# Indexer scoring reworked to handle two heads per query block as a pair, with half-height low-part matmuls

A Trainium2 kernel in raw Bass, reviewed for correctness before it was run.

## The reference

~~~python
import math
import jax, jax.numpy as jnp
from jax import lax
import numpy as np
D_MODEL = 2048
BATCH = 1
SEQ = 1024
DEPTH = 1
MIX_WIDTH = D_MODEL
LRU_WIDTH = MIX_WIDTH // 2
LRU_BLOCKS = 8
LRU_BLOCK_DIM = LRU_WIDTH // LRU_BLOCKS
CONV_WIDTH = 4
LRU_C = 8.0
ATT_WIDTH = MIX_WIDTH - LRU_WIDTH
ATT_HEADS = 8
HEAD_DIM = ATT_WIDTH // ATT_HEADS
KV_LATENT = 256
IDX_HEADS = 16
IDX_DIM = 64
INDEX_TOPK = 256
Q_BLOCK = 128
REL_BUCKETS = 32
REL_MAX_DIST = 128
EPS = 1e-6
IN_SIZES = (
    LRU_WIDTH,
    LRU_WIDTH,
    ATT_HEADS * HEAD_DIM,
    KV_LATENT,
    ATT_WIDTH,
    IDX_HEADS * IDX_DIM,
    IDX_DIM,
    IDX_HEADS,
)
IN_COLS = sum(IN_SIZES)
IN_SPLITS = tuple(int(v) for v in np.cumsum(IN_SIZES)[:-1])
kernel_name = "hymba_rglru_dsa_hybrid"
def _rmsnorm(x, g):
    x32 = x.astype(jnp.float32)
    y = x32 * lax.rsqrt(jnp.mean(x32 * x32, axis=-1, keepdims=True) + EPS)
    return (y * g.astype(jnp.float32)).astype(x.dtype)
def _layernorm(x, g, b):
    x32 = x.astype(jnp.float32)
    mu = jnp.mean(x32, axis=-1, keepdims=True)
    var = jnp.mean(jnp.square(x32 - mu), axis=-1, keepdims=True)
    y = (x32 - mu) * lax.rsqrt(var + EPS)
    return (y * g.astype(jnp.float32) + b.astype(jnp.float32)).astype(x.dtype)
def _t5_bucket(dist):
    n = jnp.maximum(dist, 0)
    max_exact = REL_BUCKETS // 2
    nf = jnp.maximum(n, 1).astype(jnp.float32)
    large = max_exact + (jnp.log(nf / max_exact) / math.log(REL_MAX_DIST / max_exact)
                         * (REL_BUCKETS - max_exact)).astype(jnp.int32)
    large = jnp.minimum(large, REL_BUCKETS - 1)
    return jnp.where(n < max_exact, n, large)
def _lru_combine(left, right):
    a1, b1 = left
    a2, b2 = right
    return a1 * a2, a2 * b1 + b2
def _rglru_branch(xa, conv_w, conv_b, wa, ba, wx, bx, lam):
    B, S, W = xa.shape
    xp = jnp.pad(xa, ((0, 0), (CONV_WIDTH - 1, 0), (0, 0)))
    xc = conv_b + sum(xp[:, j:j + S] * conv_w[j] for j in range(CONV_WIDTH))
    xb = xc.reshape(B, S, LRU_BLOCKS, LRU_BLOCK_DIM)
    r = jax.nn.sigmoid(jnp.einsum('bsgi,gij->bsgj', xb, wa).reshape(B, S, W) + ba)
    i = jax.nn.sigmoid(jnp.einsum('bsgi,gij->bsgj', xb, wx).reshape(B, S, W) + bx)
    log_a = -LRU_C * r.astype(jnp.float32) * jax.nn.softplus(-lam.astype(jnp.float32))
    a = jnp.exp(log_a)
    mult = jnp.sqrt(-jnp.expm1(2.0 * log_a))
    mult = jnp.where((jnp.arange(S) == 0)[None, :, None], 1.0, mult)
    bvals = mult * (i * xc).astype(jnp.float32)
    _, h = lax.associative_scan(_lru_combine, (a, bvals), axis=1)
    return h.astype(xa.dtype)
def _dsa_branch(q, ckv, qi, ki, wi, ckv_norm_g, ik_g, ik_b, w_uk, w_uv, rel_bias):
    B, S, _ = q.shape
    topk = min(INDEX_TOPK, S // 4)
    nblk = S // Q_BLOCK
    neg = jnp.finfo(jnp.float32).min
    q = q.reshape(B, S, ATT_HEADS, HEAD_DIM)
    q_abs = jnp.einsum('bshd,hdc->bshc', q, w_uk)
    c = _rmsnorm(ckv, ckv_norm_g)
    qi = qi.reshape(B, S, IDX_HEADS, IDX_DIM)
    ki = _layernorm(ki, ik_g, ik_b)
    wi = wi * (IDX_HEADS ** -0.5 * IDX_DIM ** -0.5)
    pos = jnp.arange(S, dtype=jnp.int32)
    def to_blocks(t):
        return jnp.moveaxis(t.reshape((B, nblk, Q_BLOCK) + t.shape[2:]), 1, 0)
    def block_fn(args):
        qa_b, qi_b, wi_b, pos_b = args
        s_idx = jnp.einsum('bqhd,bsd->bqhs', qi_b, ki).astype(jnp.float32)
        score = jnp.einsum('bqhs,bqh->bqs', jax.nn.relu(s_idx), wi_b.astype(jnp.float32))
        causal = pos[None, None, :] <= pos_b[None, :, None]
        score = jnp.where(causal, score, neg)
        _, sel = lax.top_k(score, topk)
        c_sel = jax.vmap(lambda cb, ib: cb[ib])(c, sel)
        logits = jnp.einsum('bqhc,bqkc->bqhk', qa_b, c_sel).astype(jnp.float32) * (HEAD_DIM ** -0.5)
        dist = pos_b[None, :, None] - sel
        bias = rel_bias[_t5_bucket(dist)].astype(jnp.float32)
        logits = logits + jnp.moveaxis(bias, -1, 2)
        logits = jnp.where((dist >= 0)[:, :, None, :], logits, neg)
        p = jax.nn.softmax(logits, axis=-1).astype(c.dtype)
        return jnp.einsum('bqhk,bqkc->bqhc', p, c_sel)
    o = lax.map(block_fn, (to_blocks(q_abs), to_blocks(qi), to_blocks(wi), pos.reshape(nblk, Q_BLOCK)))
    o = jnp.moveaxis(o, 0, 1).reshape(B, S, ATT_HEADS, KV_LATENT)
    out = jnp.einsum('bshc,hcd->bshd', o, w_uv)
    return out.reshape(B, S, ATT_WIDTH)
def setup_inputs(seed: int = 0) -> dict:
    key = jax.random.key(seed)
    ks = jax.random.split(key, 20)
    f32 = jnp.float32
    nrm = lambda k, shape, scale: jax.random.normal(k, shape, f32) * scale
    a0 = jax.random.uniform(ks[9], (DEPTH, LRU_WIDTH), f32, 0.9, 0.999)
    s0 = a0 ** (1.0 / LRU_C)
    lam = jnp.log(s0) - jnp.log1p(-s0)
    return {
        "x": nrm(ks[0], (BATCH, SEQ, D_MODEL), 1.0),
        "norm_g": 1.0 + nrm(ks[1], (DEPTH, D_MODEL), 0.02),
        "w_in": nrm(ks[2], (DEPTH, D_MODEL, IN_COLS), D_MODEL ** -0.5),
        "conv_w": nrm(ks[3], (DEPTH, CONV_WIDTH, LRU_WIDTH), CONV_WIDTH ** -0.5),
        "conv_b": nrm(ks[4], (DEPTH, LRU_WIDTH), 0.01),
        "lru_wa": nrm(ks[5], (DEPTH, LRU_BLOCKS, LRU_BLOCK_DIM, LRU_BLOCK_DIM), LRU_BLOCK_DIM ** -0.5),
        "lru_ba": nrm(ks[6], (DEPTH, LRU_WIDTH), 0.01),
        "lru_wx": nrm(ks[7], (DEPTH, LRU_BLOCKS, LRU_BLOCK_DIM, LRU_BLOCK_DIM), LRU_BLOCK_DIM ** -0.5),
        "lru_bx": nrm(ks[8], (DEPTH, LRU_WIDTH), 0.01),
        "lru_lambda": lam,
        "ckv_norm_g": 1.0 + nrm(ks[10], (DEPTH, KV_LATENT), 0.02),
        "idx_k_norm_g": 1.0 + nrm(ks[11], (DEPTH, IDX_DIM), 0.02),
        "idx_k_norm_b": nrm(ks[12], (DEPTH, IDX_DIM), 0.01),
        "w_uk": nrm(ks[13], (DEPTH, ATT_HEADS, HEAD_DIM, KV_LATENT), HEAD_DIM ** -0.5),
        "w_uv": nrm(ks[14], (DEPTH, ATT_HEADS, KV_LATENT, HEAD_DIM), KV_LATENT ** -0.5),
        "w_out": nrm(ks[15], (DEPTH, MIX_WIDTH, D_MODEL), MIX_WIDTH ** -0.5),
        "rel_bias": nrm(ks[16], (REL_BUCKETS, ATT_HEADS), 0.5),
        "final_norm_g": 1.0 + nrm(ks[17], (D_MODEL,), 0.02),
    }
def reference(x, norm_g, w_in, conv_w, conv_b, lru_wa, lru_ba, lru_wx, lru_bx, lru_lambda,
              ckv_norm_g, idx_k_norm_g, idx_k_norm_b, w_uk, w_uv, w_out, rel_bias, final_norm_g):
    for l in range(DEPTH):
        h = _rmsnorm(x, norm_g[l])
        proj = jnp.einsum('bsd,de->bse', h, w_in[l])
        xa, ga, q, ckv, gb, qi, ki, wi = jnp.split(proj, IN_SPLITS, axis=-1)
        ya = _rglru_branch(xa, conv_w[l], conv_b[l], lru_wa[l], lru_ba[l],
                           lru_wx[l], lru_bx[l], lru_lambda[l]) * jax.nn.silu(ga)
        yb = _dsa_branch(q, ckv, qi, ki, wi, ckv_norm_g[l], idx_k_norm_g[l], idx_k_norm_b[l],
                         w_uk[l], w_uv[l], rel_bias) * jax.nn.silu(gb)
        y = jnp.concatenate([ya, yb], axis=-1)
        x = x + jnp.einsum('bse,ed->bsd', y, w_out[l])
    return _rmsnorm(x, final_norm_g)
_drawn_inputs = setup_inputs
def setup_inputs(seed=0):
    import zlib
    import numpy as np
    out = dict(_drawn_inputs(seed))
    spreads = {}
    factors = {'norm_g': 4.841,
     'conv_b': 10.77,
     'lru_ba': 64.0,
     'lru_bx': 64.0,
     'ckv_norm_g': 8.0,
     'idx_k_norm_g': 8.0,
     'idx_k_norm_b': 8.0,
     'final_norm_g': 8.002}
    for name, (base, spread) in spreads.items():
        noise = np.random.default_rng([zlib.crc32(name.encode()), seed]).standard_normal(out[name].shape)
        drawn = base * np.exp(spread * noise) if base else spread * noise
        out[name] = __import__('jax').numpy.asarray(drawn.astype(out[name].dtype))
    for name, factor in factors.items():
        out[name] = (out[name] * factor).astype(out[name].dtype)
    return out
~~~

## The kernel before

This version passed the check below.

Parts that the change does not touch are left out, as marked.

~~~python
import math
from contextlib import ExitStack
import concourse.bass as bass
from concourse import mybir
F32 = mybir.dt.float32
F32R = mybir.dt.float32r
BF16 = mybir.dt.bfloat16
ALU = mybir.AluOpType
ACT = mybir.ActivationFunctionType
AX = mybir.AxisListType
ds = bass.ds
P = 128
D = 2048
S = 1024
KT = D // P
QB = S // P
LRU = 1024
G = LRU // P
CONV = 4
NH = 8
HD = 128
C = 256
CT = C // P
IH = 16
ID = 64
TOPK = 256
BUCKETS = 32
MAX_DIST = 128
EPS = 1e-6
NT = 512
COL_XA, COL_GA, COL_Q, COL_CKV, COL_GB, COL_QI, COL_KI = 0, 1024, 2048, 3072, 3328, 4352, 5376
KW = ID + IH
PIECES = 4
PK = KT // PIECES
T_KW, T_C, T_QI, T_LRU, T_ATT = 0, 1, 3, 11, 27
TILES = 43
PARS = (CONV + 4) * G + CT + 2
XB = 4
AHEAD = 3
FIRST_SCORED = TOPK // P
UNITS = 2 * (QB - FIRST_SCORED)
FULL = sum((q + 1) * P for q in range(QB))
OFF = [P * q * (q + 1) // 2 for q in range(QB)]
SCORED = FULL - OFF[FIRST_SCORED]
NEG = -3.0e38
TAKEN = -3.38e38
BIG = 1.0e30
ROUNDS = TOPK // 8
BR = 3 * P
OC = 512
OCH = D // OC
OPK = 2
OP = KT // OPK
HALF_T = 4
CHUNKS = 2 * OCH
# ... lines 56 to 72 left out
def layer(nc, a, out):
    x, w_in, w_out = a["x"][0], a["w_in"][0], a["w_out"][0]
    yl_d = nc.dram_tensor("y_lru_dram", [G, P, S], F32).ap()
    q_d = nc.dram_tensor("q_dram", [NH, P, S], F32).ap()
    gate_d = nc.dram_tensor("gate_dram", [NH, P, S], F32).ap()
    c_d = nc.dram_tensor("c_dram", [CT, P, S], F32).ap()
    wk_d = nc.dram_tensor("wuk_dram", [NH, P, CT, HD], F32).ap()
    bias_h = nc.dram_tensor("bias_rows", [NH, P * BR], F32)
    bias_d = bias_h.ap()
    ctx = ExitStack()
    with ctx:
        def sem(name):
            return ctx.enter_context(nc.semaphore(name))
        def alloc(stack):
            return lambda name, shape, dt=F32: stack.enter_context(nc.sbuf_tensor(name, shape, dt))
# ... lines 88 to 212 left out
        PS = [ctx.enter_context(nc.psum_tensor(f"ps{i}", [P, S], F32)) for i in range(4)]
        PJ, X = PS[0:2], PS[2:4]
        PROB_AT = [15 * P, 16 * P, 18 * P, 8 * P, 0, 15 * P, 8 * P, 0]
        prob = [prob_sb[:, PROB_AT[q]:PROB_AT[q] + (q + 1) * P] for q in range(QB)]
        LG = [PS[0][:, 0:NT], PS[0][:, NT:S], PS[1][:, 0:NT], PS[1][:, NT:S], PS[2], PS[0], PS[1], PS[2]]
        LAST = [3, 4, 4, 5, 5, 4, 3, 3]
# ... lines 219 to 337 left out
        def _(sp):
# ... lines 339 to 386 left out
            lru_loads(0)
            sp.wait_ge(ix_acc, 8 + 8 * UNITS)
            gate_loads(0)
            with sp.Fori(1, G) as g:
# ... lines 391 to 397 left out
            def att_stores(h):
                sp.wait_ge(pj_free[1], h + T_ATT // 2 + 2)
                sp.dma_start(q_d[ds(h, 1)].rearrange("o p s -> (o p) s"), av[:, :]).then_inc(q_st, 16)
                sp.wait_ge(pj_free[0], h + (T_ATT + 1) // 2 + 2)
                sp.dma_start(gate_d[ds(h, 1)].rearrange("o p s -> (o p) s"), rg[:, :]).then_inc(gate_st, 16)
            att_loads(0)
# ... lines 404 to 412 left out
            with sp.Fori(2, NH) as h:
                att_loads(h)
                att_stores(h - 1)
            def kv_loads(h, p, early=False):
                sp.wait_ge(wk_lo_s, h + 1)
                sp.dma_start(wk[:, :, :], wk_d[ds(h, 1)].rearrange("o p t d -> (o p) t d")).then_inc(kv_ld[p], 16)
# ... lines 419 to 552 left out
        def _(act):
            nc.scalar.sem_inc(ix_relu, 2)
            nc.scalar.sem_inc(pj_free[0], 1)
            nc.scalar.sem_inc(pj_free[1], 1)
            nc.scalar.sem_inc(p_cp, 4)
            nc.scalar.sem_inc(o_sq, 1)
# ... lines 559 to 562 left out
            step = Tally(act_step)
            done = lambda t: 4 * t + 8
            def square(i):
                act.wait_ge(x_in[i] if i < XB else x_rest[i - XB], 16)
                step.did(nc.scalar.activation(junk[:, :], xin[:, i % XB, :], ACT.Square,
                                              accum_out=stat[:, i % XB:i % XB + 1]))
# ... lines 569 to 603 left out
            act.wait_ge(w_used, done(0))
            nc.scalar.activation(kw_sb[:, :], PJ[0][0:KW, :], ACT.Copy).then_inc(pj_free[0], 1)
            high(2)
            act.wait_ge(w_used, done(1))
            nc.scalar.activation(c_sb[:, 0, :], PJ[1][:, :], ACT.Copy).then_inc(pj_free[1], 1)
            act.wait_ge(pj_free[1], 2)
            nc.scalar.activation(c_sq[:, 0, :], c_sb[:, 0, :], ACT.Square).then_inc(c_sq_s, 1)
            act.wait_ge(k_dev, 1)
            nc.scalar.activation(k_t[:, :], kw_sb[0:ID, :], ACT.Square).then_inc(k_sq, 1)
            high(3)
            act.wait_ge(w_used, done(2))
            nc.scalar.activation(c_sb[:, 1, :], PJ[0][:, :], ACT.Copy).then_inc(pj_free[0], 1)
            act.wait_ge(pj_free[0], 3)
            nc.scalar.activation(c_sq[:, 1, :], c_sb[:, 1, :], ACT.Square).then_inc(c_sq_s, 1)
            act.wait_ge(k_var, 1)
            nc.scalar.activation(k_t[:, :], X[1][0:ID, :], ACT.Sqrt, bias=eps[0:ID, :]).then_inc(k_sd, 1)
            act.wait_ge(k_nrm, 1)
            nc.scalar.activation(k_t[:, :], kw_sb[0:ID, :], ACT.Identity, scale=k_gb[:, 0:1],
                                 bias=k_gb[:, 1:2]).then_inc(k_ln, 1)
            act.wait_ge(k_ln, 1)
            nc.scalar.activation(ki_hi[0:ID, :], k_t[:, :], ACT.Copy).then_inc(k_ln, 1)
            nc.scalar.activation(ki_hi[ID:P, :], k_t[:, :], ACT.Copy).then_inc(k_ln, 1)
            high(4)
            act.wait_ge(sp_in, 1)
            nc.scalar.activation(sp_t[:, 1, :], sp_t[:, 0, :], ACT.Exp).then_inc(sp_exp, 1)
            act.wait_ge(c_var, 1)
            nc.scalar.activation(c_rs[:, :], X[1][:, :], ACT.Sqrt, bias=eps[:, :]).then_inc(c_sd, 1)
            act.wait_ge(ki_done, 2)
            act.wait_ge(w_tp, 1)
            def stacks(t, par):
                act.wait_ge(w_used, done(t))
                act.wait_ge(ix_mm, t * UNITS - UNITS * (T_QI - 1))
                nc.scalar.activation(stack_a[par][0:ID, :], PJ[par][0:ID, :], ACT.Copy).then_inc(st_hi, 1)
                nc.scalar.activation(stack_b[par][ID:P, :], PJ[par][ID:P, :], ACT.Copy).then_inc(st_hi, 1)
            def relus(t, ms):
                for m in ms:
                    q = FIRST_SCORED + m % (UNITS // 2)
                    w = (q + 1) * P
                    k = t * UNITS + (m - UNITS * T_QI)
                    act.wait_ge(ix_mm, k + 1 + 2 * UNITS)
                    act.wait_ge(ix_acc, k + 7)
                    nc.scalar.activation(relu[m % 2][:, 0:w], X[m % 2][:, 0:w], ACT.Relu).then_inc(ix_relu, 1)
            def act_b(t, par):
                stacks(t - 1, 1 - par)
                for j in range(PIECES):
                    high(t + 1, [j])
                    relus(t - 1, range(min(4 * j, UNITS), min(4 * j + 4, UNITS)))
            act_b(T_QI + 1, 0)
            act.wait_ge(c_st, 16 * CT)
            with act.Fori(0, 3) as i:
                act_b(i * 2 + (T_QI + 2), 1)
                act_b(i * 2 + (T_QI + 3), 0)
            act_b(T_LRU, 1)
            act.wait_ge(ix_acc, 8 + 8 * UNITS)
            act.wait_ge(dec_s, 1)
            def lru(g, first=False):
                par = lambda k: lru_p[:, k, ds(g, 1)]
                if not first:
                    high(g * 2 + (T_LRU + 1))
                act.wait_ge(w_used, g * 8 + done(T_LRU))
                act.wait_ge(y_lru, g + 1)
                nc.scalar.activation(xc[:, :], PJ[1][:, :], ACT.Identity, scale=conv_w[:, CONV - 1, ds(g, 1)],
                                     bias=par(0)).then_inc(xc0, 1)
                act.wait_ge(gw_in, g * 32 + 32)
                nc.scalar.activation(wg_hi[:, :, :], w_gates[:, :, :], ACT.Copy).then_inc(wg_hi_s, 1)
                act.wait_ge(pj_free[1], g + T_LRU // 2 + 2)
                nc.scalar.activation(xc_hi[:, :], xc[:, :], ACT.Copy).then_inc(xc_hi_s, 1)
                high(g * 2 + (T_LRU + 2))
                act.wait_ge(gates_mm, g + 2)
                nc.scalar.activation(rg[:, :], X[0][:, :], ACT.Sigmoid, bias=par(1)).then_inc(r_sig, 1)
                nc.scalar.activation(ig[:, :], X[1][:, :], ACT.Sigmoid, bias=par(2)).then_inc(i_sig, 1)
                act.wait_ge(y_st, 16 * g + 16)
                nc.scalar.activation(sg[:, :], PJ[0][:, :], ACT.Sigmoid).then_inc(g_sig, 1)
# ... lines 677 to 682 left out
                nc.scalar.activation(th[:, :], th[:, :], ACT.Sqrt).then_inc(root, 1)
            lru(0, first=True)
            with act.Fori(1, G) as g:
                step.enter(g - 1, 1)
                lru(g)
                step.leave(G - 1)
            act.wait_ge(y_lru, G + 1)
            def high_wk(p, turn):
                act.wait_ge(kv_ld[p], turn * 32 + 32)
                nc.scalar.activation(wk_hi[:, :, :], wk[:, :, :], ACT.Copy).then_inc(wk_hi_s, 1)
            def att(h, last):
                high(h * 2 + (T_ATT + 1))
                act.wait_ge(w_used, h * 8 + done(T_ATT))
                act.wait_ge(q_st, h * 16 + 16)
                nc.scalar.activation(av[:, :], PJ[1][:, :], ACT.Copy, scale=-HD ** -0.5).then_inc(pj_free[1], 1)
                if not last:
                    high(h * 2 + (T_ATT + 2))
                else:
                    act.wait_ge(c_ld, 16)
                    act.wait_ge(w_used, 4 * (TILES - 1) + G // PK + 4)
                    nc.scalar.activation(c_hi, c_t[:, :, :], ACT.Copy).then_inc(c_hi_s, 1)
                    high_wk(0, 0)
                act.wait_ge(w_used, h * 8 + done(T_ATT + 1))
                act.wait_ge(pj_free[0], h + (T_ATT + 1) // 2 + 1)
                nc.scalar.activation(ig[:, :], PJ[0][:, :], ACT.Sigmoid).then_inc(d_sig, 1)
            att(0, False)
            for k in range(2):
                if k == 0:
# ... lines 711 to 714 left out
            with act.Fori(1, NH - 1) as h:
                att(h, False)
            att(NH - 1, True)
            def kv(h, p, part, ks=range(2)):
                for k in ks:
                    act.wait_ge(kv_mm_s, 4 * h + 2 * part + k + 1)
                    src = X[1][:, k * NT:(k + 1) * NT]
                    if part == 0:
                        dst = kT[p][:, k * NT:(k + 1) * NT]
                    else:
                        dst, src = vN[p][:, 4 * k:4 * k + 4, :], src.rearrange("p (t d) -> p t d", d=HD)
                    nc.scalar.activation(dst, src, ACT.Copy).then_inc(kv_cp, 1)
# ... lines 727 to 730 left out
            def p_copy(h, q):
# ... lines 732 to 734 left out
                nc.scalar.activation(pT[(q // 2) % 2][:, 0:q + 1, (q % 2) * P:(q % 2) * P + P],
                                     LG[q][:, 0:(q + 1) * P].rearrange("p (t s) -> p t s", s=P),
                                     ACT.Copy).then_inc(p_cp, 1)
            def act_head(h, p, turn=None, last=False):
                for q in range(QB):
                    p_copy(h, q)
# ... lines 741 to 772 left out
            def out_high(cg, js):
                for j in js:
                    act.wait_ge(wo_in[j % 4], 32 * cg + 16 * (j // 4) + 16)
                    act.wait_ge(wo_used, 8 * cg + j + 1)
                    nc.scalar.activation(wo_hi[:, j % 2, :, :], wo_raw[:, j % 4, :, :], ACT.Copy
                                         ).then_inc(wo_hi_s, 1)
            def squares(cg, c, half=None):
                for q in range(HALF_T):
                    act.wait_ge(o_add, 4 * cg + q + 9)
# ... lines 782 to 788 left out
            def root_mean(q, n):
                act.wait_ge(f_tot, 1 if n > 1 else q + 2)
                nc.scalar.activation(fstat[:, 1, q:q + n], fstat[:, 0, q:q + n], ACT.Sqrt, scale=1.0 / D,
                                     bias=eps[:, :]).then_inc(f_sd, 1)
# ... lines 793 to 817 left out
        def _(pe):
            nc.tensor.sem_inc(w_used, PIECES)
            nc.tensor.sem_inc(wo_used, 2)
            nc.tensor.sem_inc(ix_mm, 2 * UNITS)
            nc.tensor.sem_inc(gates_mm, 1)
            nc.tensor.sem_inc(p_tp, 3)
            nc.tensor.sem_inc(ro_mm, 4)
            pe.wait_ge(bias_in, 32)
            nc.tensor.matmul(X[0][0:NH, 0:BR], rel[:, :], onehot[:, :], start=True, stop=True).then_inc(bias_mm, 1)
            pe.wait_ge(id_made, 1)
            pe.wait_ge(bias_cp, 1)
            def triple(o, j, k, n, m):
                kt = j * PK + k
                hi, lo = hT_hi[:, kt, n * NT:(n + 1) * NT], hT_lo[:, kt, n * NT:(n + 1) * NT]
                whi, wlo = w_hi[:, j, k, 0:m], w_lo[:, j, k, 0:m]
                nc.tensor.matmul(o, wlo, hi, start=(kt == 0), stop=False)
                nc.tensor.matmul(o, whi, lo, start=False, stop=False)
                return nc.tensor.matmul(o, whi, hi, start=False, stop=(kt == KT - 1))
            def turn_x(i):
                pe.wait_ge(x_norm, i + 1)
                for j in range(2):
                    pe.wait_ge(h_lo, 2 * i + j + (1 if i < XB else 3))
                    for n in range(8):
                        last = nc.tensor.transpose(x_bank(i, j)[:, n * P:(n + 1) * P],
                                                   xin[:, i % XB, (8 * j + n) * P:(8 * j + n + 1) * P], ident[:, :])
                    last.then_inc(x_tp, 1)
            for i in range(QB):
                turn_x(i)
                if i >= XB:
                    pe.wait_ge(h_lo, 4 + 2 * XB)
                    pe.wait_ge(w_lo_s, i - XB + 1 + PIECES)
                    for k in range(PK):
                        triple(PJ[0][0:KW, 0:NT], i - XB, k, 0, KW)
            pe.wait_ge(h_lo, 4 + 2 * QB)
            def project_tile(t, par, turn, m=P, between=None, ns=range(2)):
                pe.wait_ge(pj_free[par], turn + 1)
                for j in range(PIECES):
                    pe.wait_ge(w_lo_s, 4 * t + j + 1 + PIECES)
                    for k in range(PK):
                        kt = j * PK + k
                        for n in ns:
                            last = triple(PJ[par][0:m, n * NT:(n + 1) * NT], j, k, n, m)
                        if k == PK - 1:
                            last.then_inc(w_used, 1)
                        if between:
                            between(kt)
            project_tile(0, 0, 0, m=KW, ns=[1])
            pe.wait_ge(small_in, 16 * 8)
            nc.tensor.transpose(X[1][:, 0:PARS], par_rows[:, :], ident[0:PARS, 0:PARS]).then_inc(small_tp, 1)
            project_tile(1, 1, 0)
            pe.wait_ge(small_cp, 1)
            pe.wait_ge(pj_free[0], 2)
            pe.wait_ge(ones_made, 1)
            for n in range(2):
                last = nc.tensor.matmul(X[0][0:ID, n * NT:(n + 1) * NT], ones_k[:, :],
                                        kw_sb[0:ID, n * NT:(n + 1) * NT], start=True, stop=True)
            last.then_inc(k_mean, 1)
            project_tile(2, 0, 1)
            pe.wait_ge(k_sq, 1)
            for n in range(2):
                last = nc.tensor.matmul(X[1][0:ID, n * NT:(n + 1) * NT], ones_k[:, :],
                                        k_t[:, n * NT:(n + 1) * NT], start=True, stop=True)
            last.then_inc(k_var, 1)
            for q in range(QB):
                last = nc.tensor.transpose(X[0][:, q * IH:(q + 1) * IH], kw_sb[ID:KW, q * P:(q + 1) * P],
                                           ident[ID:KW, ID:KW])
            last.then_inc(w_tp, 1)
            project_tile(3, 1, 1)
            pe.wait_ge(c_sq_s, 2)
            pe.wait_ge(k_sd, 1)
            for n in range(2):
                for t in range(CT):
                    last = nc.tensor.matmul(X[1][:, n * NT:(n + 1) * NT], ones_c[:, :],
                                            c_sq[:, t, n * NT:(n + 1) * NT], start=(t == 0), stop=(t == CT - 1))
            last.then_inc(c_var, 1)
            def score(t, par, turn, ms, first=False):
                for m in ms:
                    q = FIRST_SCORED + m % (UNITS // 2)
                    w = (q + 1) * P
                    k = t * UNITS + (m - UNITS * T_QI)
                    if m == 0:
                        pe.wait_ge(pj_free[par], turn + 2)
                    if m == 0 and first:
                        pe.wait_ge(ki_done, 2)
                        pe.wait_ge(c_sd, 1)
                        pe.wait_ge(w_nat_s, 1)
                    pe.wait_ge(ix_relu, k + 1)
                    st = (stack_a, stack_b)[m // (UNITS // 2)][par]
                    for n in range(0, w, NT):
                        e = min(n + NT, w)
                        nc.tensor.matmul(X[m % 2][:, n:e], st[:, q * P:(q + 1) * P], ki_lo[:, n:e],
                                         start=True, stop=False)
                        last = nc.tensor.matmul(X[m % 2][:, n:e], st[:, q * P:(q + 1) * P], ki_hi[:, n:e],
                                                start=False, stop=True)
                    last.then_inc(ix_mm, 1)
            def step_b(t, par, turn, first=False):
                before = turn - 1 + par
                project_tile(t, par, turn, between=lambda kt: score(
                    t - 1, 1 - par, before, range(kt - 3, kt - 2) if 3 <= kt < UNITS + 3 else [], first))
            step_b(T_QI + 1, 0, 2, first=True)
            with pe.Fori(0, 3) as i:
                step_b(i * 2 + (T_QI + 2), 1, i + 2)
                step_b(i * 2 + (T_QI + 3), 0, i + 3)
            step_b(T_LRU, 1, T_LRU // 2)
            def lru(g, first=False):
                if not first:
                    project_tile(g * 2 + T_LRU, 1, g + T_LRU // 2)
                project_tile(g * 2 + (T_LRU + 1), 0, g + (T_LRU + 1) // 2)
                pe.wait_ge(gates_lo_s, g + 1)
                pe.wait_ge(i_sig, g + 1)
                for k in range(2):
                    for n in range(2):
                        o, tok = X[k][:, n * NT:(n + 1) * NT], slice(n * NT, (n + 1) * NT)
                        nc.tensor.matmul(o, wg_lo[:, k, :], xc_hi[:, tok], start=True, stop=False)
                        nc.tensor.matmul(o, wg_hi[:, k, :], xc_lo[:, tok], start=False, stop=False)
                        last = nc.tensor.matmul(o, wg_hi[:, k, :], xc_hi[:, tok], start=False, stop=True)
                last.then_inc(gates_mm, 1)
            lru(0, first=True)
            with pe.Fori(1, G) as g:
                lru(g)
            project_tile(T_ATT, 1, T_ATT // 2)
            project_tile(T_ATT + 1, 0, (T_ATT + 1) // 2)
            pe.wait_ge(wuk_in, 16)
            pe.wait_ge(i_sig, G + 1)
            for k in range(2):
                for n in range(8):
                    h, t = (8 * k + n) // CT, n % CT
                    last = nc.tensor.transpose(X[k][:, n * P:(n + 1) * P], wuk[:, h, t * P:(t + 1) * P], ident[:, :])
                last.then_inc(wuk_tp, 1)
            with pe.Fori(1, NH) as h:
                project_tile(h * 2 + T_ATT, 1, h + T_ATT // 2)
                project_tile(h * 2 + (T_ATT + 1), 0, h + (T_ATT + 1) // 2)
            def keys(o, k):
                for t in range(CT):
                    hi, lo = (hT[:, G - CT + t, k * NT:(k + 1) * NT] for hT in (hT_hi, hT_lo))
                    nc.tensor.matmul(o, wk_lo[:, t, :], hi, start=(t == 0), stop=False)
                    nc.tensor.matmul(o, wk_hi[:, t, :], lo, start=False, stop=False)
                    last = nc.tensor.matmul(o, wk_hi[:, t, :], hi, start=False, stop=(t == CT - 1))
                return last
            def kv_mm(h, p, part, turn):
                if part == 0:
                    pe.wait_ge(wk_lo_s, h + 2)
                else:
                    pe.wait_ge(kv_ld[p], turn * 32 + 32)
                for k in range(2):
                    if part == 0:
                        pe.wait_ge(o_used, 4 * h - 1 + k)
                    else:
                        pe.wait_ge(kv_cp, 4 * h + k + 1)
                    o = X[1][:, k * NT:(k + 1) * NT]
                    if part == 0:
                        last = keys(o, k)
                    else:
                        for s in range(4):
                            for t in range(CT):
# ... lines 973 to 975 left out
                    last.then_inc(kv_mm_s, 1)
            def logits(h, q, p, turn):
                w = (q + 1) * P
                if q == 0:
                    pe.wait_ge(qb_ld[p], turn * 32 + 32)
                    pe.wait_ge(kv_cp, 4 * h + 2)
                pe.wait_ge(p_cp, 8 * h + q + 5 - LAST[q])
                for n in range(0, w, NT):
                    e = min(n + NT, w)
                    last = nc.tensor.matmul(LG[q][:, n:e], qT[p][:, q * P:(q + 1) * P], kT[p][:, n:e],
                                            start=True, stop=True)
                last.then_inc(lg_mm, 1)
            def turn_p(h, q):
# ... lines 989 to 993 left out
            def read_out(h, pr, p, last_head):
                pe.wait_ge(p_cp, 8 * h + 2 * pr + 6)
                if pr == 0:
                    pe.wait_ge(kv_cp, 4 * h + 4)
                if pr < 2 and not last_head:
                    pe.wait_ge(kv_cp, 4 * h + pr + 7)
                else:
                    pe.wait_ge(o_used, 4 * h + pr + 3)
                k = pr % 2
                for t in range(2 * pr + 2):
                    c0 = P if t == 2 * pr + 1 else 0
                    last = nc.tensor.matmul(X[1][:, k * NT + c0:k * NT + 2 * P], vN[p][:, t, :],
                                            pT[k][:, t, c0:2 * P], start=(t == 0), stop=(t == 2 * pr + 1))
                last.then_inc(ro_mm, 1)
            def pe_head(h, p, turn_next, last=False):
                for q in range(QB):
                    if q > 0:
# ... lines 1011 to 1029 left out
            for k in range(2):
                keys(X[1][:, k * NT:(k + 1) * NT], k).then_inc(kv_mm_s, 1)
            kv_mm(0, 0, 1, 0)
            pe.wait_ge(pj_free[0], TILES // 2 + 2)
            pe.wait_ge(pj_free[1], TILES // 2 + 1)
            logits(0, 0, 0, 0)
            logits(0, 1, 0, 0)
# ... lines 1037 to 1071 left out
            for q in range(HALF_T):
                pe.wait_ge(o_add, 4 * (CHUNKS - 1) + q + 1)
                for kt in range(KT):
                    if q == 0 and kt % OPK == 0:
                        pe.wait_ge(wo_lo_s, OP * (CHUNKS - 2) + 2 * (kt // OPK) + 6)
                    tok = slice((HALF_T + q) * P, (HALF_T + q + 1) * P)
                    whi, wlo = hT_hi[:, kt, 0:OC], hT_lo[:, kt, 0:OC]
# ... lines 1079 to 1084 left out
        def _(dve):
# ... lines 1086 to 1107 left out
            def low_x(i):
                for j in range(2):
                    dve.wait_ge(h_hi, 2 * i + j + 1)
                    part = (slice(None), slice(8 * j, 8 * j + 8), slice(i * P, (i + 1) * P))
                    tt(hT_lo[part], x_bank(i, j).rearrange("p (t s) -> p t s", s=P),
                       hT_hi[part].bitcast(F32), ALU.subtract).then_inc(h_lo, 1)
# ... lines 1114 to 1119 left out
            dve.wait_ge(bias_st, 16)
            chain(nc.vector.memset(ones_k[:, :], 1.0 / ID))
            nc.vector.memset(ones_c[:, :], 1.0 / C).then_inc(ones_made, 1)
            chain(nc.vector.memset(scores[:, :], 0.0))
            dve.wait_ge(consts, 1)
            for q in range(FIRST_SCORED, QB):
                s = step.did(nc.vector.tensor_copy(scores[:, off(q) + q * P:off(q) + (q + 1) * P], causal[:, :]))
            dve.wait_ge(dve_step, s)
            dve.wait_ge(small_cp, 1)
            lam = lru_p[:, 3, :]
            chain(nc.vector.tensor_scalar(sp_t[:, 4, :], lam, -1.0, None, ALU.mult))
            chain(nc.vector.tensor_scalar(sp_t[:, 2, :], sp_t[:, 4, :], 0.0, None, ALU.max))
            tt(sp_t[:, 0, :], sp_t[:, 4, :], lam, ALU.min).then_inc(sp_in, 1)
            dve.wait_ge(k_mean, 1)
            tt(kw_sb[0:ID, :], kw_sb[0:ID, :], X[0][0:ID, :], ALU.subtract).then_inc(k_dev, 1)
            dve.wait_ge(k_sd, 1)
            chain(nc.vector.reciprocal(k_t[:, :], k_t[:, :]))
            tt(kw_sb[0:ID, :], kw_sb[0:ID, :], k_t[:, :], ALU.mult).then_inc(k_nrm, 1)
            dve.wait_ge(w_tp, 1)
            nc.vector.tensor_scalar(w_nat[:, :, :], X[0][:, 0:QB * IH].rearrange("p (q h) -> p q h", h=IH),
                                    IH ** -0.5 * ID ** -0.5, None, ALU.mult).then_inc(w_nat_s, 1)
            dve.wait_ge(k_ln, 3)
            tt(ki_lo[0:ID, :], k_t[:, :], ki_hi[0:ID, :].bitcast(F32), ALU.subtract).then_inc(ki_done, 1)
            tt(ki_lo[ID:P, :], k_t[:, :], ki_hi[0:ID, :].bitcast(F32), ALU.subtract).then_inc(ki_done, 1)
            dve.wait_ge(sp_exp, 1)
            z, s_, q_, p_ = (sp_t[:, k, :] for k in (1, 3, 4, 0))
            chain(nc.vector.tensor_scalar(s_, z, 2.0, None, ALU.add))
            chain(nc.vector.reciprocal(s_, s_))
            chain(tt(s_, s_, z, ALU.mult))
            chain(tt(q_, s_, s_, ALU.mult))
            chain(nc.vector.tensor_scalar(p_, q_, 1.0 / 13, None, ALU.mult))
            for n in (11, 9, 7, 5, 3):
                chain(stt(p_, p_, 1.0 / n, q_, ALU.add, ALU.mult))
            chain(stt(p_, p_, 1.0, s_, ALU.add, ALU.mult))
            chain(stt(p_, p_, 2.0, sp_t[:, 2, :], ALU.mult, ALU.add))
            chain(nc.vector.tensor_scalar(decay[:, 0, :], p_, 8.0, None, ALU.mult))
            nc.vector.tensor_scalar(decay[:, 1, :], p_, -8.0, None, ALU.mult).then_inc(dec_s, 1)
            def stacks(t, par):
                dve.wait_ge(st_hi, t * 2 - 2 * (T_QI - 1))
                tt(stack_a[par][ID:P, :], PJ[par][0:ID, :], stack_a[par][0:ID, :].bitcast(F32), ALU.subtract)
                tt(stack_b[par][0:ID, :], PJ[par][ID:P, :], stack_b[par][ID:P, :].bitcast(F32), ALU.subtract
                   ).then_inc(pj_free[par], 1)
            def norm_latent(j):
                tok = slice(j * S // 4, (j + 1) * S // 4)
                if j == 0:
                    dve.wait_ge(c_sd, 1)
                chain(nc.vector.reciprocal(c_rs[:, tok], c_rs[:, tok]))
                for t in range(CT):
                    stt(c_sb[:, t, tok], c_sb[:, t, tok], c_g[:, t:t + 1], c_rs[:, tok], ALU.mult, ALU.mult
                        ).then_inc(c_done, 1)
            def add_scores(t, first=False):
                for m in range(UNITS):
                    if first and m % 2 == 1 and m < 8:
                        norm_latent(m // 2)
                    q = FIRST_SCORED + m % (UNITS // 2)
                    w = (q + 1) * P
                    k = t * UNITS + (m - UNITS * T_QI)
                    dve.wait_ge(ix_relu, k + 3)
                    dve.wait_ge(ix_acc, k + 3)
                    acc = scores[:, off(q):off(q) + w]
                    head = t * 2 + (m // (UNITS // 2) - 2 * T_QI)
                    stt(acc, relu[m % 2][:, 0:w], w_nat[:, q, ds(head, 1)], acc, ALU.mult, ALU.add
                        ).then_inc(ix_acc, 1)
            def dve_b(t, par, first=False):
                stacks(t - 1, 1 - par)
                add_scores(t - 1, first)
            dve_b(T_QI + 1, 0, first=True)
            with dve.Fori(0, 3) as i:
                dve_b(i * 2 + (T_QI + 2), 1)
                dve_b(i * 2 + (T_QI + 3), 0)
            stacks(T_QI + 7, 0)
            add_scores(T_QI + 7)
            dve.wait_ge(ix_acc, 8 + 8 * UNITS)
            def top_rounds(n):
                for _ in range(n):
                    for q in range(FIRST_SCORED, QB):
                        found = step.did(nc.vector.max(top8[:, q, :], scores[:, off(q):off(q) + (q + 1) * P]))
                    dve.wait_ge(dve_step, found)
                    hold()
                    for q in range(FIRST_SCORED, QB):
                        left = scores[:, off(q):off(q) + (q + 1) * P]
                        marked = step.did(nc.vector.match_replace(left, top8[:, q, :], left, TAKEN))
                    dve.wait_ge(dve_step, marked)
                    hold()
            per = ROUNDS // (G + NH)
            with dve.Fori(0, G) as g:
                step.enter(g, 2 + 12 * per + 4)
                dve.wait_ge(xc0, g + 1)
                xa = PJ[1]
                for n in (1, 2, 3):
                    tap = stt(xc[:, n:], xa[:, 0:S - n], conv_w[:, CONV - 1 - n, ds(g, 1)], xc[:, n:],
                              ALU.mult, ALU.add)
                    if n < 3:
                        chain(tap)
                    else:
                        tap.then_inc(pj_free[1], 1)
                dve.wait_ge(wg_hi_s, g + 1)
                tt(wg_lo[:, :, :], w_gates[:, :, :], wg_hi[:, :, :].bitcast(F32), ALU.subtract)
# ... lines 1218 to 1224 left out
                dve.wait_ge(g_sig, g + 1)
                tt(sg[:, :], PJ[0][:, :], sg[:, :], ALU.mult).then_inc(pj_free[0], 1)
                dve.wait_ge(root, g + 1)
                chain(nc.vector.memset(th[:, 0:1], 1.0))
# ... lines 1229 to 1233 left out
            def finish_gate(h):
                dve.wait_ge(d_sig, h + 1)
                dve.wait_ge(gate_st, h * 16 + 16)
                tt(rg[:, :], PJ[0][:, :], ig[:, :], ALU.mult).then_inc(pj_free[0], 1)
            with dve.Fori(0, NH - 1) as h:
                step.enter(h, 12 * per)
# ... lines 1240 to 1242 left out
            top_rounds(per)
            for q in range(FIRST_SCORED, QB):
                nc.vector.tensor_scalar(mask[:, OFF[q]:OFF[q] + (q + 1) * P], scores[:, off(q):off(q) + (q + 1) * P],
                                        (NEG + TAKEN) / 2, BIG, ALU.is_gt, ALU.mult)
# ... lines 1247 to 1251 left out
            finish_gate(NH - 1)
            def softmin(h, q, p, turn):
                w = (q + 1) * P
                n = min(w, 2 * P)
                if q == 0:
                    dve.wait_ge(qb_ld[p], turn * 32 + 32)
                dve.wait_ge(lg_mm, 8 * h + q + 1)
                lg = LG[q]
# ... lines 1260 to 1262 left out
                nc.vector.tensor_tensor_reduce(prob[q], lg[:, 0:w], mask[:, OFF[q]:OFF[q] + w],
                                               1.0, 3.0e38, ALU.add, ALU.min, sums[:, q, 0:1]
                                               ).then_inc(lg_used, 1)
            def normalise(h, q):
                dve.wait_ge(p_exp, 8 * h + q + 1)
                chain(nc.vector.reciprocal(sums[:, q, 2:3], sums[:, q, 1:2]))
                nc.vector.tensor_scalar(prob[q], prob[q], sums[:, q, 2:3], None, ALU.mult).then_inc(p_norm, 1)
            def gated(h, r):
                dve.wait_ge(ro_mm, 4 * h + r + 5)
                dve.wait_ge(gate_ld[r % 2], h * 32 + 16 * (r // 2) + 16)
                dve.wait_ge(y_att, 4 * h + r + 1)
                tt(yf[:, :], X[1][:, (r % 2) * NT:(r % 2) * NT + 2 * P], gate[:, r % 2, :], ALU.mult).then_inc(o_used, 1)
            def cut_y(h, r):
                tok = slice(2 * r * P, 2 * (r + 1) * P)
# ... lines 1277 to 1281 left out
            def low_y(h, k):
                dve.wait_ge(yl_hi, 2 * h + k + 1)
                piece = (slice(None), ds(h, 1), slice(k * NT, (k + 1) * NT))
                tt(hT_lo[piece], yl_raw[:, :].rearrange("p (o s) -> p o s", o=1),
                   hT_hi[piece].bitcast(F32), ALU.subtract).then_inc(yl_lo, 1)
            def dve_head(h, p, turn, last=False):
                for q in range(QB):
                    if q < QB - AHEAD:
# ... lines 1290 to 1322 left out
            dve.wait_ge(y_att, 4 * NH + 1)
            def add_residual(cg, c, u, half=None):
                for q in range(HALF_T):
                    if q < HALF_T - 1 or half == 1:
# ... lines 1327 to 1329 left out
                    r = res[q][:, ds(c * OC, OC)]
                    tt(r, PS[2 * u + q // 2][:, (q % 2) * NT:(q % 2) * NT + OC], r, ALU.add).then_inc(o_add, 1)
                    if half == 1:
                        final_norm(cg, q, 1)
                if half == 0:
                    final_norm(cg, 0, HALF_T)
            def final_norm(cg, q, n):
                dve.wait_ge(o_sq, 4 * cg + q + n + 1)
                nc.vector.reduce_sum(fstat[:, 0, q:q + n], ssq[:, q:q + n, :], AX.X).then_inc(f_tot, 1)
                dve.wait_ge(f_sd, 1 if n > 1 else q + 2)
                chain(nc.vector.reciprocal(fstat[:, 2, q:q + n], fstat[:, 1, q:q + n]))
                for k in range(q, q + n):
# ... lines 1342 to 1362 left out
_INS = ["x", "norm_g", "w_in", "conv_w", "conv_b", "lru_wa", "lru_ba", "lru_wx", "lru_bx", "lru_lambda",
        "ckv_norm_g", "idx_k_norm_g", "idx_k_norm_b", "w_uk", "w_uv", "w_out", "rel_bias", "final_norm_g"]
def kernel(**inputs):
# ... lines 1366 to 1372 left out
    for name, v in values.items():
        arrays[f"in_{name}"] = v
        aps[name] = nc.dram_tensor(f"in_{name}", v.shape, mybir.dt.from_np(v.dtype), kind="ExternalInput").ap()
    out = nc.dram_tensor("out_0", (1, S, D), F32, kind="ExternalOutput").ap()
# ... lines 1377 to 1380 left out
~~~

## The change

The scoring step now takes both heads of a projected tile for one query block together, head A in `X[0]` and head B in `X[1]`. Each head keeps its full-height product of the stacked high and low query parts with `ki_hi`. The correction with `ki_lo` uses only the 64 partitions that hold the high query part, so the two corrections sit on different row halves of the PE array and can overlap, and the negligible low-by-low term is dropped. The Relu and accumulate loops are renumbered so that unit `m` means block `m // 2` and head `m % 2`.

~~~diff
--- before.py
+++ after.py
@@ -636,9 +636,9 @@
                 nc.scalar.activation(stack_a[par][0:ID, :], PJ[par][0:ID, :], ACT.Copy).then_inc(st_hi, 1)
                 nc.scalar.activation(stack_b[par][ID:P, :], PJ[par][ID:P, :], ACT.Copy).then_inc(st_hi, 1)
             def relus(t, ms):
                 for m in ms:
-                    q = FIRST_SCORED + m % (UNITS // 2)
+                    q = FIRST_SCORED + m // 2
                     w = (q + 1) * P
                     k = t * UNITS + (m - UNITS * T_QI)
                     act.wait_ge(ix_mm, k + 1 + 2 * UNITS)
                     act.wait_ge(ix_acc, k + 7)
@@ -889,32 +889,35 @@
                 for t in range(CT):
                     last = nc.tensor.matmul(X[1][:, n * NT:(n + 1) * NT], ones_c[:, :],
                                             c_sq[:, t, n * NT:(n + 1) * NT], start=(t == 0), stop=(t == CT - 1))
             last.then_inc(c_var, 1)
-            def score(t, par, turn, ms, first=False):
-                for m in ms:
-                    q = FIRST_SCORED + m % (UNITS // 2)
-                    w = (q + 1) * P
-                    k = t * UNITS + (m - UNITS * T_QI)
-                    if m == 0:
-                        pe.wait_ge(pj_free[par], turn + 2)
-                    if m == 0 and first:
-                        pe.wait_ge(ki_done, 2)
-                        pe.wait_ge(c_sd, 1)
-                        pe.wait_ge(w_nat_s, 1)
-                    pe.wait_ge(ix_relu, k + 1)
-                    st = (stack_a, stack_b)[m // (UNITS // 2)][par]
-                    for n in range(0, w, NT):
-                        e = min(n + NT, w)
-                        nc.tensor.matmul(X[m % 2][:, n:e], st[:, q * P:(q + 1) * P], ki_lo[:, n:e],
-                                         start=True, stop=False)
-                        last = nc.tensor.matmul(X[m % 2][:, n:e], st[:, q * P:(q + 1) * P], ki_hi[:, n:e],
-                                                start=False, stop=True)
-                    last.then_inc(ix_mm, 1)
+            def score(t, par, turn, r, first=False):
+                q = FIRST_SCORED + r
+                w = (q + 1) * P
+                tok = slice(q * P, (q + 1) * P)
+                k = t * UNITS + (2 * r - UNITS * T_QI)
+                if r == 0:
+                    pe.wait_ge(pj_free[par], turn + 2)
+                if r == 0 and first:
+                    pe.wait_ge(ki_done, 2)
+                    pe.wait_ge(c_sd, 1)
+                    pe.wait_ge(w_nat_s, 1)
+                pe.wait_ge(ix_relu, k + 2)
+                chunks = [(n, min(n + NT, w)) for n in range(0, w, NT)]
+                for x, st in zip(X, (stack_a[par], stack_b[par])):
+                    for n, e in chunks:
+                        nc.tensor.matmul(x[:, n:e], st[:, tok], ki_hi[:, n:e], start=True, stop=False)
+                for n, e in chunks:
+                    one = nc.tensor.matmul(X[0][:, n:e], stack_a[par][0:ID, tok], ki_lo[0:ID, n:e],
+                                           start=False, stop=True)
+                    two = nc.tensor.matmul(X[1][:, n:e], stack_b[par][ID:P, tok], ki_lo[ID:P, n:e],
+                                           start=False, stop=True)
+                one.then_inc(ix_mm, 1)
+                two.then_inc(ix_mm, 1)
             def step_b(t, par, turn, first=False):
                 before = turn - 1 + par
-                project_tile(t, par, turn, between=lambda kt: score(
-                    t - 1, 1 - par, before, range(kt - 3, kt - 2) if 3 <= kt < UNITS + 3 else [], first))
+                project_tile(t, par, turn, between=lambda kt: score(t - 1, 1 - par, before, (kt - 3) // 2, first)
+                             if kt in range(3, UNITS + 3, 2) else None)
             step_b(T_QI + 1, 0, 2, first=True)
             with pe.Fori(0, 3) as i:
                 step_b(i * 2 + (T_QI + 2), 1, i + 2)
                 step_b(i * 2 + (T_QI + 3), 0, i + 3)
@@ -1170,15 +1173,15 @@
             def add_scores(t, first=False):
                 for m in range(UNITS):
                     if first and m % 2 == 1 and m < 8:
                         norm_latent(m // 2)
-                    q = FIRST_SCORED + m % (UNITS // 2)
+                    q = FIRST_SCORED + m // 2
                     w = (q + 1) * P
                     k = t * UNITS + (m - UNITS * T_QI)
                     dve.wait_ge(ix_relu, k + 3)
                     dve.wait_ge(ix_acc, k + 3)
                     acc = scores[:, off(q):off(q) + w]
-                    head = t * 2 + (m // (UNITS // 2) - 2 * T_QI)
+                    head = t * 2 + (m % 2 - 2 * T_QI)
                     stt(acc, relu[m % 2][:, 0:w], w_nat[:, q, ds(head, 1)], acc, ALU.mult, ALU.add
                         ).then_inc(ix_acc, 1)
             def dve_b(t, par, first=False):
                 stacks(t - 1, 1 - par)
~~~

## The check

The check is the build for the chip, then a run in the instruction-level simulator with its race detector on. The run must end, and the outputs must be finite and agree with the reference within bounds. The ways it can end:

A. it passes
B. a data race: two accesses to the same memory (SBUF, PSUM or DRAM) that nothing orders, a PSUM bank conflict among them
C. a semaphore race: a wait that different increments can meet, or an increment or clear that is not ordered with a wait and can change what the wait sees
D. deadlock or hang: instructions wait on each other for ever, whether the build finds the cycle, the simulator stops, or the run times out
E. NaN or inf turns up in an output or on the way
F. wrong values: finite, but they differ from the reference by more than the check allows
G. a read of memory that was never written or still holds another tile's data, or an access out of bounds
H. the build refuses the kernel: no space, an operand or instruction that the hardware rules do not allow, or a check of the builder such as low-precision accumulation
I. the chip stops the program with an error

## The review, before the run

**Unit numbering.** `UNITS` is 12. `kt in range(3, UNITS + 3, 2)` gives 3, 5, …, 13, so `r` runs 0 to 5 and every block is scored once. Even units are stack_a in `X[0]`, odd units stack_b in `X[1]`. `relus` uses `X[m % 2]` and `add_scores` uses `head = t * 2 + (m % 2 - 2 * T_QI)`. These agree.

**PSUM.** Each 512-column chunk is one bank, and each bank gets `start=True` once, then one `start=False` matmul. The two 64-row matmuls write `X[0]` and `X[1]`, so these two row tiles never share a bank. Operands start together at partition 0 or 64. Safe.

**`X` reuse.** `ix_relu` starts at 2. Pair `r` overwrites both buffers, so it needs all `k` earlier Relus; `pe.wait_ge(ix_relu, k + 2)` asks exactly that. Safe.

**`ix_mm`.** It starts at 24 and gets two increments per pair, `one` before `two`. Relu `k` waits for `k + 25`. The stack reuse wait still counts 12 per tile. Safe.

**Deadlock.** Pair 1 at kt 5 needs Relus 0 and 1, which ACT runs after `high(t + 1, [0])`. On the natural reading that needs piece 0 consumed, which happens at kt 3. Pair 3 (kt 9) and pair 5 (kt 13) resolve the same way against pieces 1 and 2. No cycle found.

**`relu` buffers.** ACT waits `ix_acc >= k + 7`. The closing wait `8 + 8 * UNITS` over 96 units implies a start value of 8, so units up to `k - 2` are done. That is right for two buffers.

**Accumulation in `scores` (least trust).** The `stt` reads and writes `acc = scores[:, off(q):off(q) + w]` in place. Its direct guard against earlier writers is the self-wait `dve.wait_ge(ix_acc, k + 3)`. With a start of 8, this proves `k - 5` accumulations complete, that is, units 0 to `k - 6`.

Under the old order `q = FIRST_SCORED + m % 6`, the previous writer of the block was exactly unit `k - 6`, so the wait was tight. With `q = FIRST_SCORED + m // 2`, unit `2r + 1` reads and rewrites the block unit `2r` has just written. The distance is now 1, but the wait still covers a distance of 6.

Take the first tile, `m = 9`, `k = 9`. The wait asks for 12, so units 0 to 3 are known done. Unit 8 wrote the same 896 columns of block 6; waiting for it would need `ix_acc >= 17`.

Other waits do not close the gap. `ix_relu >= k + 3` proves Relu 9 is done, but Relu 9 itself waited only for `ix_acc >= 16`, which is units 0 to 7. Nothing orders accumulation 9 after accumulation 8's write.

In the first tile, units 1, 3, 5 and 7 are probably covered by the `chain` inside `norm_latent`, which sits between the pair. Units 9 and 11, and all six pairs of the seven later tiles, have no such cover.

Program order on VectorE is not enough. The Trainium skill's VectorE page says the pipeline drain does not make a same-engine read-after-write safe and that a semaphore is needed. This kernel follows that throughout: `chain(tap)` in the convolution, the chained softplus series, and this `ix_acc` self-wait itself. A race detector that required those waits would flag two dependent `stt` instructions with none. For odd units the wait should be `k + 8`; for even units the previous writer is unit `k - 11`, so `k + 3` suffices.

**Numerics.** The dropped low-by-low term is the one `triple` already drops. It is too small to matter except at near-ties in the top-k.

**Build rules.** A reduced-precision matmul on 64 rows at partition 64 looks new among the visible code. No stated rule forbids it.

Chances: A 5%, B 86%, C 2%, D 2%, E 0.5%, F 1.5%, G 0.5%, H 2%, I 0.5%.

Forecast: B

## The result

The version failed with a data race.

~~~text
RaceCondition: Single-core race (core 0)
READ(scores) without proper synchronization with prior op WRITE(scores) which is DVE instruction #89, but this READ is only synchronized with DVE instructions through #88.
Prior Instruction I-6707 : DVE TensorScalarPtr wait:S[ix_acc]>=11 out=[dt.float32@scores_set+2304:[[4224, 128], [1, 896]]] in=[dt.float32@relu0_set:[[1024, 128], [1, 896]], dt.float32@w_nat_set+96:[[128, 128], [1, 1]], dt.float32@scores_set+2304:[[4224, 128], [1, 896]]] op0=AluOpType.mult reverse0=False op1=AluOpType.add reverse1=False apply_transpose=False is_tensor_scalar_addr=False is_scalar_tensor_tensor=True is_tensor_tensor_scan=False negate_second_output=False  update:S[ix_acc]++1
Current Instruction I-6710 : DVE TensorScalarPtr wait:S[ix_acc]>=12 out=[dt.float32@scores_set+2304:[[4224, 128], [1, 896]]] in=[dt.float32@relu1_set:[[1024, 128], [1, 896]], dt.float32@w_nat_set+97:[[128, 128], [1, 1]], dt.float32@scores_set+2304:[[4224, 128], [1, 896]]] op0=AluOpType.mult reverse0=False op1=AluOpType.add reverse1=False apply_transpose=False is_tensor_scalar_addr=False is_scalar_tensor_tensor=True is_tensor_tensor_scan=False negate_second_output=False  update:S[ix_acc]++1
~~~

## The repair

A later version passed the same check. Against the failing version:

~~~diff
--- before.py
+++ after.py
@@ -1172,19 +1172,19 @@
                         ).then_inc(c_done, 1)
             def add_scores(t, first=False):
                 for m in range(UNITS):
                     if first and m % 2 == 1 and m < 8:
                         norm_latent(m // 2)
                     q = FIRST_SCORED + m // 2
                     w = (q + 1) * P
                     k = t * UNITS + (m - UNITS * T_QI)
                     dve.wait_ge(ix_relu, k + 3)
-                    dve.wait_ge(ix_acc, k + 3)
+                    dve.wait_ge(ix_acc, k + 3 if m % 2 == 0 else k + 8)
                     acc = scores[:, off(q):off(q) + w]
                     head = t * 2 + (m % 2 - 2 * T_QI)
                     stt(acc, relu[m % 2][:, 0:w], w_nat[:, q, ds(head, 1)], acc, ALU.mult, ALU.add
                         ).then_inc(ix_acc, 1)
             def dve_b(t, par, first=False):
                 stacks(t - 1, 1 - par)
                 add_scores(t - 1, first)
             dve_b(T_QI + 1, 0, first=True)
             with dve.Fori(0, 3) as i:
~~~

## Why

The fault is a self-wait on the vector engine that kept its old count while the order of work under it changed. In `add_scores`, each accumulation reads and rewrites `acc = scores[:, off(q):off(q) + w]`. Against earlier writers it is guarded by `dve.wait_ge(ix_acc, k + 3)`.

The increments that start `ix_acc` stand in omitted lines, but other waits give the value. The closing wait is `8 + 8 * UNITS`, and eight tiles of 12 units make 96 increments, so the semaphore starts at 8. `k + 3` therefore proves `k - 5` accumulations, that is, units 0 to `k - 6`.

With `q = FIRST_SCORED + m % (UNITS // 2)`, the previous writer of a block was unit `k - 6`, exactly the last one covered. With `q = FIRST_SCORED + m // 2`, an odd unit follows its even partner on the same block, so the previous writer is unit `k - 1`. The wait does not reach it.

The message can be counted back to the trip. A width of 896 gives `q = 6`, hence `m` is 8 or 9. The offset 2304 is `OFF[6] - OFF[2]`, 2688 − 384. `w_nat_set+96` and `+97` are block 6 with heads 0 and 1, so this is the first scored tile. There `k = m`, and the waits `>=11` and `>=12` are `k + 3` for units 8 and 9.

The phrase "only synchronized with DVE instructions through #88" also fits. Unit 8 is #89, so unit 7, the accumulation issued just before it, is #88 if stand-alone waits are not numbered. Unit 9 waits for `ix_relu >= 12`, which Relu 9 supplies. Relu 9 waited for `ix_acc >= 16`, that is, units 0 to 7. The path through ScalarE thus stops one unit short of the writer that matters.

The earlier odd units 1, 3, 5 and 7 depend on their partners in the same way, yet none was reported before unit 9. Each has `norm_latent` between it and its partner, and that begins with a chained reciprocal. The definition of `chain` is omitted. If it waits for the instruction it wraps, it orders the preceding accumulation too, which would explain why unit 9 is the first to fail.

The repair changes one line: `dve.wait_ge(ix_acc, k + 3 if m % 2 == 0 else k + 8)`. For an odd unit, `k + 8` less the start of 8 leaves `k` increments, so units 0 to `k - 1` are complete, the partner included. For an even unit, the previous writer of its block is the odd unit of the previous tile, unit `k - 11`. The unchanged `k + 3` covers it.

This is a cure: the wait is on the increment attached to the producing `stt` itself. It cannot hang, because the producers stand earlier in the same engine's program order. The repair touches nothing else, so the paired matmuls, the Relu renumbering and the half-height products stand as they were in a version that passes.

The failing run stopped at the first report. That unit 11 and the odd units of later tiles would also have been reported follows from the same arithmetic and is not run.

## On a chip

The Trainium skill's VectorE page says the drain does not make a same-engine read-after-write safe, and it measured stale reads of a tail the previous instruction had just written, so the ordering is missing on a chip too. Whether this full-width, same-order update would actually return stale sums there is not settled by anything shown.

## The review in hindsight

The review found the fault, the instruction pair and the letter. The deciding step was to turn the wait into a set of finished units and compare it with the new previous writer: "The distance is now 1, but the wait still covers a distance of 6."

It then tested the one other path that could have ordered the pair, Relu 9's wait for `ix_acc >= 16`, and found "units 0 to 7". The tool's "through #88" fits that same bound. It also set apart units 1, 3, 5 and 7 because of `norm_latent`, which left unit 9 as the first to fail, as the run showed.

Its proposed wait, `k + 8` for odd units with `k + 3` kept for even ones, is the repair that passed.

## What to carry to other kernels

When a change reorders the units of a loop, recompute every wait whose constant encodes the distance to the previous writer of the same memory, even where the line itself is not edited. Subtract the start value, list which units the wait proves finished, and check that the new previous writer is among them. Do this for an engine's waits on itself as well: program order on VectorE does not order an in-place accumulation behind the one before it. Follow indirect paths through other engines to their exact last unit, since one can stop a single step short.
